# A change to a kernel

A Trainium2 kernel in Tile. Each change is traced through the code before it is run; then its result is given, and at the end why.

## The inputs

From the reference program:

~~~python
D_MODEL = 1024
BATCH = 1
SEQ = 256
DEPTH = 1
A_HEADS = 8
A_KV_HEADS = 2
A_HEAD_DIM = 64
IDX_HEADS = 8
IDX_DIM = 64
TOPK_MAX = 256
B_HEADS = 8
B_HEAD_DIM = 64
A_WIDTH = A_HEADS * A_HEAD_DIM
B_WIDTH = B_HEADS * B_HEAD_DIM
MIX_WIDTH = A_WIDTH + B_WIDTH
A_KV_WIDTH = A_KV_HEADS * A_HEAD_DIM
IDX_Q_WIDTH = IDX_HEADS * IDX_DIM
IN_SPLITS = (A_WIDTH, A_KV_WIDTH, A_KV_WIDTH, IDX_Q_WIDTH, IDX_DIM, IDX_HEADS,
             B_WIDTH, B_WIDTH, B_WIDTH, B_HEADS)
IN_COLS = sum(IN_SPLITS)
Q_BLOCK = 128
N_GROUPS = 4
EXPERTS_PER_GROUP = 8
N_EXPERTS = N_GROUPS * EXPERTS_PER_GROUP
TOPK_EXPERT = 2
D_FF_EXPERT = D_MODEL // 4
N_MOD = 6
EPS = 1e-6
HG_HEADS = 4
HG_KDIM = 128
HG_VDIM = 128
HG_WIDTH = HG_HEADS * HG_KDIM
CHUNK = 32
LRU_WIDTH = 512
LRU_BLOCKS = 8
LRU_BLOCK_DIM = LRU_WIDTH // LRU_BLOCKS
CONV_WIDTH = 4
LRU_C = 8.0
D_MIX = HG_WIDTH + LRU_WIDTH
D_IN = 4 * HG_WIDTH + 2 * LRU_WIDTH
D_FF = -(-8 * D_MODEL // (3 * 256)) * 256
def setup_inputs(seed=0):
    out = dict(first_inputs(seed))
    for name, value in second_inputs(seed + 1).items():
        if name != "x":
            out[name + "_2"] = value
    return out
def setup_inputs(seed=0):
    import zlib
    import numpy as np
    out = dict(_drawn_inputs(seed))
    spreads = {}
    factors = {'g_mix': 2.753,
     'g_out_a': 8.0,
     'g_out_b': 8.0,
     'g_ffn': 7.174,
     'b_group': 8.0,
     'b_router': 8.0,
     'g_final': 15.637,
     'mix_norm_w_2': 3.579,
     'hg_norm_w_2': 24.143,
     'lru_ba_2': 55.975,
     'lru_bx_2': 40.81,
     'ffn_norm_w_2': 13.013,
     'final_norm_w_2': 7.468,
     'conv_b_2': 5.985}
    for name, (base, spread) in spreads.items():
        noise = np.random.default_rng([zlib.crc32(name.encode()), seed]).standard_normal(out[name].shape)
        drawn = base * np.exp(spread * noise) if base else spread * noise
        out[name] = __import__('jax').numpy.asarray(drawn.astype(out[name].dtype))
    for name, factor in factors.items():
        out[name] = (out[name] * factor).astype(out[name].dtype)
    return out
~~~

## The kernel

This version passes the check below. Parts that the changes do not touch are left out, as marked.

~~~python
from contextlib import ExitStack
import concourse.bass as bass
import concourse.tile as tile
from concourse import mybir
from concourse._compat import with_exitstack
FT = mybir.dt.float32
FR = mybir.dt.float32r
BF = mybir.dt.bfloat16
I32 = mybir.dt.int32
AF = mybir.ActivationFunctionType
OP = mybir.AluOpType
AX = mybir.AxisListType
PSUM = bass.MemoryType.PSUM
T = 256
D = 1024
EPS = 1e-6
NEG = -(2.0 ** 100)
GONE = -3.0e38
# ... lines 19 to 30 stand in the diff
    pe, act, dve, pool = nc.tensor, nc.scalar, nc.vector, nc.gpsimd
    def dram(name, off, ap):
        a = A[name]
        return bass.AP(tensor=a.tensor, offset=a.offset + off, ap=ap)
    const = ctx.enter_context(tc.tile_pool(name="const", bufs=1))
    raw = ctx.enter_context(tc.tile_pool(name="raw", bufs=RAW1))
    ps = ctx.enter_context(tc.tile_pool(name="ps", bufs=8, space=PSUM))
    small = ctx.enter_context(tc.tile_pool(name="small", bufs=2))
    def bank(shape, name):
        return ps.tile(shape, FT, name=name, tag="bank")
    RAW = 2048
    trickle = []
    def load(name, shape, *src):
        n = 1
        for s in shape:
            n *= s
        t = raw.tile([128, RAW], FT, name=name, tag="raw")
        v = t[:, :n]
        if len(shape) == 2:
            v = v.rearrange("p (a b) -> p a b", a=shape[0])
        for i, s_ in enumerate(src):
            n = shape[0] // len(src)
            tc.keep_in_program_order(nc.sync.dma_start(v[:, n * i:n * i + n] if len(src) > 1 else v, s_))
        for _ in range(2):
            if trickle:
                dst, src_ = trickle.pop(0)
                tc.keep_in_program_order(nc.sync.dma_start(dst, src_))
# ... lines 58 to 62 left out
    def held(ins):
        if holding:
            tc.keep_in_program_order(ins)
# ... lines 66 to 68 left out
    def hilo(hi, lo, src, eng=dve):
        held(act.activation(hi, src, AF.Copy))
        held(eng.tensor_tensor(lo, src, f32(hi), op=OP.subtract))
    def split(src, name, n, eng=dve):
        hi = spl.tile([128, 1024], FR, name=name + "h", tag="hi")[:, :n]
        lo = spl.tile([128, 1024], FR, name=name + "l", tag="lo")[:, :n]
        hilo(hi, lo, src, eng)
        return hi, lo
    def held_pe(ins):
        if len(holding) > 1:
            tc.keep_in_program_order(ins)
    def mm(o, lhsT, rhs, start, stop):
        held_pe(pe.matmul(o, lhsT, rhs, start=start, stop=stop, skip_group_check=True))
    def warm(n):
        if n:
            p = bank([128, 128], "p_warm")
            for _ in range(n):
                tc.keep_in_program_order(
                    pe.matmul(p, ident, ones, start=True, stop=True, skip_group_check=True))
# ... lines 88 to 94 left out
    act.dma_start(bcol, dram("b_ada", 0, [[8, 128], [D, 6], [1, 8]]))
# ... lines 96 to 98 left out
    def ada_piece(v):
        w = wada.setdefault(v, [])
        q = len(w)
        w.append(load(f"wada{v}_{q}", (2, D), dram("w_ada", 2 * q * 6 * D + v * D,
                                                   [[8 * 6 * D, 128], [6 * D, 2], [1, D]])))
    WIN = 2896
    def win_load(c0, n):
        return [load_cols(f"win{c0}_{k}", "w_in", WIN, c0, n, 4 * k, 4) for k in range(2)]
    xt = const.tile([128, 2, D], FT, name="xt")
    modrow = const.tile([128, 2, D], FT, name="modrow")
# ... lines 109 to 111 left out
    raw2 = pr2.enter_context(tc.tile_pool(name="raw2", bufs=RING.count(2)))
# ... lines 113 to 115 left out
    a0 = p1.enter_context(tc.tile_pool(name="a0", bufs=1, side="right"))
# ... lines 117 to 125 left out
    for _ in range(4):
        ada_piece(0)
    tc.keep_in_program_order(nc.sync.dma_start(xt, dram("x", 0, [[D, 128], [128 * D, 2], [1, D]])))
    for _ in range(4):
        ada_piece(1)
    def small_load(dst, src):
        trickle.append((dst, src))
# ... lines 133 to 152 left out
    small_load(wst[:, 1:5], dram("w_router", 0, [[64, 128], [8 * D, 4], [1, 64]]))
# ... lines 154 to 156 left out
    for half in range(2):
        small_load(modrow[32 * half:32 * half + 1, 0, 0:512],
                          dram("b_ada", 2 * D + 512 * half, [[D, 1], [1, 512]]))
    small_load(modrow[0:1, 1], dram("b_ada", 5 * D, [[D, 1], [1, D]]))
# ... lines 161 to 169 left out
    for name in 'bq bq bk 2 2 bk bv bv 3 5 aq kv 2 2 3 3 aq 3 5 5 5 4 4 4 4'.split():
        if name == "kv":
            w_kv = load_cols("wkv", "w_in", WIN, 512, 256, 0, 8)
        elif name in COLS:
            c0, n = COLS[name]
            k = len(later[name])
            later[name].append(load_cols(f"win{c0}_{k}", "w_in", WIN, c0, n, 4 * k, 4))
        else:
            ada_piece(int(name))
    wo = []
    def wob_load():
        for i in range(2):
            wo.append(load(f"wob{i}", (2, D), dram("w_out", (512 + 256 * i) * D,
                                                  [[D, 128], [128 * D, 2], [1, D]])))
    ORDER = [[4 * q + c for c in range(4)] for q in range(NEXP // 4)]
    loads = [(e, k) for u in ORDER for k in "gud" for e in u]
    W, last = {}, []
    def load_experts(n):
        for _ in range(n):
            if not loads:
                return
            i = len(W)
# ... lines 192 to 198 stand in the diff
            if k == "d" and e in ORDER[-1]:
                last.append((v, name, e))
                if len(last) == 4:
                    for o, w in LAST:
                        for v_, n_, e_ in last:
                            tc.keep_in_program_order(
                                nc.sync.dma_start(v_[:, :, o:o + w],
                                                  dram(n_, e_ * D * 256 + o, [[2048, 128], [D, 2], [1, w]])))
            else:
                tc.keep_in_program_order(
                    nc.sync.dma_start(v, dram(name, e * D * 256, [[2048, 128], [shape[1], shape[0]], [1, shape[1]]])))
            W[e, k] = v
    def woa_load():
        for i in range(2):
            w = raw.tile([128, RAW], FT, name=f"woa{i}", tag="raw")
            v = w[:, :2048].rearrange("p (a b) -> p a b", a=2)
            for g in range(2):
                tc.keep_in_program_order(
                    nc.sync.dma_start(v[64 * g:64 * g + 64],
                                      dram("w_out", (g * 256 + 2 * i * 64) * D, [[D, 64], [64 * D, 2], [1, D]])))
            wo.append(v)
    ident = const.tile([128, 128], FT, name="ident")
    pool.memset(ident, 1.0)
    pool.affine_select(ident, ident, pattern=[[-1, 128]], base=0, channel_multiplier=1,
                       compare_op=OP.is_equal, fill=0.0)
    ident_b = const.tile([128, 128], BF, name="ident_b")
    dve.tensor_copy(ident_b, ident)
# ... lines 226 to 235 left out
    for o in range(2):
        dve.tensor_copy(dup[:, 64 * o:64 * o + 64], ident[:80, 0:64])
    maskb = a1.tile([128, 128], BF, name="maskb")
# ... lines 239 to 241 left out
    negsel = a1.tile([128, 8, 128], BF, name="negsel")
# ... lines 243 to 249 left out
    ali = a1.tile([128, 8, T], BF, name="ali")
# ... lines 251 to 254 left out
    trib = const.tile([128, 128], BF, name="trib")
# ... lines 256 to 258 left out
    oneb = const.tile([128, 128], BF, name="oneb")
# ... lines 260 to 267 left out
    cs = const.tile([128, 8], FT, name="cs")
    dve.tensor_mul(cs, sg, c8)
    csr = a1.tile([128, 8, 32], FT, name="csr")
    dve.tensor_copy(csr, cs[:, :, None].to_broadcast([128, 8, 32]))
    modcol = const.tile([128, 4, 8], FT, name="modcol")
    def ada(v):
# ... lines 274 to 286 left out
        if row:
            m = modrow[:, v // 3]
            dve.tensor_tensor(part, p, m[:, 0:512], op=OP.add)
            for half in range(2):
                p = bank([128, 512], "p_row")
                mm(p, selh[:, half, :], part, True, True)
                act.activation(m[:, 512 * half:512 * half + 512], p, AF.Copy)
        else:
            act.activation(part, p, AF.Copy)
# ... lines 296 to 301 left out
    def gate_row():
        m = modrow[:, 1]
        for q in range(4):
            for jj in range(2):
                w = wada[5][q][:, jj]
                act.activation(w, w, AF.Copy, scale=cs[:, 2 * q + jj:2 * q + jj + 1])
                pool.tensor_tensor(m, m, w, op=OP.add)
            yield
    def gate_row_end():
        m = modrow[:, 1]
        b = [bank([128, 512], "p_row") for _ in range(2)]
        for half in range(2):
            mm(b[half], ones, m[:, 512 * half:512 * half + 512], True, True)
        for half in range(2):
            act.activation(m[:, 512 * half:512 * half + 512], b[half], AF.Copy)
# ... lines 317 to 321 left out
    def rstd_of(ssq, n, name, post=None):
        t = small.tile(list(ssq.shape), FT, name=name + "s", tag="ns")
        held(act.activation(t, ssq, AF.Sqrt, bias=epsc[:, 0:1], scale=1.0 / n))
        r = post if post is not None else small.tile(list(ssq.shape), FT, name=name + "r", tag="nr")
        dve.reciprocal(r, t)
        return r
    def sumsq(src, name, junk):
        s = small.tile([128, 1], FT, name=name)
        act.activation(junk, src, AF.Square, accum_out=s)
        return s
    def transpose_block(src, banks, t):
        for j in range(8):
            pe.transpose(banks[j // 2][:, j % 2, t * 128:t * 128 + 128], src[:, j::8], ident)
    def transposes(src, by_column=False):
        out_ = [bank([128, 2, T], "p_tr") for _ in range(4)]
        if by_column:
            for j in range(8):
                for t in range(2):
                    pe.transpose(out_[j // 2][:, j % 2, t * 128:t * 128 + 128], src[:, t, j::8], ident)
        else:
            for t in range(2):
                transpose_block(src[:, t], out_, t)
        return out_
    def scaled(banks, scale, bias, hi, lo, keep):
        for j in range(8):
            p = banks[j // 2][:, j % 2]
            sc = scale[:, j:j + 1]
            if bias is None:
                act.activation(hi[:, j], p, AF.Copy, scale=sc)
                dve.scalar_tensor_tensor(lo[:, j], p, sc, f32(hi[:, j]), op0=OP.mult, op1=OP.subtract)
            else:
# ... lines 353 to 355 left out
                (dve if j % 2 else pool).tensor_tensor(lo[:, j], full, f32(hi[:, j]), op=OP.subtract)
    xn = prob1.rearrange("p (t a) b -> p t (a b)", t=2)
    g0, g1 = ada(0), ada(1)
    for _ in g0:
        pass
    for t in range(2):
        r = rstd_of(sumsq(xt[:, t], "ss", xn[:, t]), D, "rs")
        dve.tensor_scalar(xn[:, t], xt[:, t], r, None, op0=OP.mult)
    next(g1)
    xTb = [bank([128, 2, T], "p_tr") for _ in range(4)]
# ... lines 366 to 368 left out
    for _ in g1:
# ... lines 370 to 383 left out
    cumR = a1.tile([128, T], BF, name="cumR")
# ... lines 385 to 389 left out
    def proj_fm(w, dst, scale, perm=False):
        banks = []
        for jp in range(4):
            def cut(jp=jp):
                src = w[jp // 2][:, 2 * (jp % 2):2 * (jp % 2) + 2, :]
                if not perm:
                    return split(src.rearrange("p a b -> p (a b)"), "wi", 1024)
                hi = spl.tile([128, 1024], FR, name="wih", tag="hi")
                lo = spl.tile([128, 1024], FR, name="wil", tag="lo")
                for jj in range(2):
                    v = [x[:, jj * 512:jj * 512 + 512].rearrange("p (r g d) -> p r g d", r=4, g=2)
                         for x in (hi, lo)]
                    hilo(v[0], v[1], src[:, jj].rearrange("p (g r d) -> p r g d", g=2, r=4))
                return hi, lo
            def prod(hi, lo, jp=jp):
                if jp == 0:
                    banks.extend(bank([128, 2, T], "p_w") for _ in range(2))
# ... lines 407 to 412 left out
                if jp == 3:
                    for b in range(2):
                        act.activation(dst[:, 2 * b:2 * b + 2], banks[b], AF.Copy, scale=scale)
            yield cut, prod
    def proj_ik():
# ... lines 418 to 423 left out
        def prod(hi, lo):
# ... lines 425 to 427 left out
            act.activation(ikw, p, AF.Copy)
        yield cut, prod
    def proj_bv():
        pvb = []
        for jp in range(4):
# ... lines 433 to 435 left out
            def prod(hi, lo, jp=jp):
                if jp == 0:
                    pvb.extend(bank([128, 512], "p_bv") for _ in range(2))
# ... lines 439 to 444 left out
                if jp == 3:
                    for t in range(2):
                        act.activation(bv[:, t], pvb[t], AF.Copy)
            yield cut, prod
    def proj_kv():
        pk = []
        for jq in range(2):
            def cut(jq=jq):
                return split(w_kv[:, 4 * jq:4 * jq + 4, :].rearrange("p a b -> p (a b)"), "wkv", 1024)
            def prod(hi, lo, jq=jq):
# ... lines 455 to 461 left out
                if jq == 1:
                    act.activation(akv, pk[0], AF.Copy)
            yield cut, prod
    trb, add_outs = [], []
    def turn_x(t):
        b = [bank([128, 4, 128], "p_tr") for _ in range(2)]
        for j in range(8):
            held_pe(pe.transpose(b[j // 4][:, j % 4], xt[:, t, j::8], ident))
# ... lines 470 to 478 left out
    def proj_out(part_, oh, ol, rs):
        acc, kept = [], []
        for r in range(4):
            def cut(r=r):
                return split(wo[2 * part_ + r // 2][:, r % 2], "wo", 1024)
            def prod(hi, lo, r=r):
                if r == 0:
                    acc.extend([bank([128, 512], "p_wo") for _ in range(2)] for _ in range(2))
# ... lines 487 to 513 left out
    def forget():
        p = bank([128, T], "p_dup")
        mm(p, dup, ikw, True, True)
        act.activation(ikT, p, AF.Copy)
        p = bank([128, 2, 80], "p_iwt")
        for t in range(2):
            pe.transpose(p[:, t], ikw[:, t * 128:t * 128 + 128], ident[:80, :80])
# ... lines 521 to 530 left out
        dve.scalar_tensor_tensor(lf, z, 0.0, na, op0=OP.min, op1=OP.subtract)
        yield
        p = bank([8, T], "p_lft")
        for t in range(2):
            pe.transpose(p[:, t * 128:t * 128 + 128], lf[:, t], ident)
# ... lines 536 to 539 left out
        dve.tensor_tensor(rest, cum, cumR[0:8], op=OP.subtract)
        dve.tensor_copy(cumR[32:40], rest)
        dve.tensor_tensor(cumR[64:72], rest, cumR[32:40], op=OP.subtract)
        yield
        p = bank([128, 2, 8], "p_cq")
        for t in range(2):
            pe.transpose(p[:, t], cum[:, t * 128:t * 128 + 128], ident[:8, :8])
# ... lines 547 to 549 left out
    def indexer(t):
# ... lines 551 to 557 left out
        rl = prob1 if t else a0.tile([128, 8, n], FT, name="rl", tag="P0")
        banks = [bank([128, hpb, n], "p_dot") for _ in range(nb)]
# ... lines 560 to 584 left out
        sb = a1.tile([128, n], BF, name=f"selb{t}")
# ... lines 586 to 588 left out
    def attn(kind, t):
# ... lines 590 to 593 left out
        if kind == "a" and t == 0:
            p = bank([128, 2, 128], "p_av")
            for t_ in range(2):
                pe.transpose(p[:, t_], akv[:, 1, t_ * 128:t_ * 128 + 128], ident)
            dve.tensor_copy(av, p)
        banks = [bank([128, hpb, n], "p_sc") for _ in range(nb)]
        for k in range(4):
            for o in range(2):
# ... lines 602 to 604 left out
                if kind == "a":
                    mm(d, aqT[rs_, k, ts], akv[rs_, 0, 0:n], True, False)
                    mm(d, ident_b, ali[:, i, T - n:], False, False)
                    mm(d, ident_b, sel[t], False, True)
                else:
                    mm(d, bqT[rs_, k, ts], bkT[rs_, k, 0:n], True, False)
                    mm(d, negsel[:, 2 * k + o], cumR[:, 0:n], False, False)
                    mm(d[:, ts], ident_b, maskb, False, True)
        P = prob1 if t else a0.tile([128, 8, n], FT, name=kind + "P", tag="P0")
# ... lines 614 to 617 left out
        for i, b in enumerate(banks):
            s = slice(i * hpb, (i + 1) * hpb)
            dve.tensor_reduce(mx[:, s], b, axis=AX.X, op=OP.max)
            if kind == "a":
                dve.tensor_scalar(bias[:, s], mx[:, s], -1.0, None, op0=OP.mult)
            else:
                s_ = cumq[:, t].rearrange("p o k -> p (o k)")[:, s]
                dve.tensor_tensor(mx[:, s], mx[:, s], s_, op=OP.add)
                dve.tensor_tensor(bias[:, s], s_, mx[:, s], op=OP.subtract)
            for k in range(hpb):
                h = i * hpb + k
                act.activation(P[:, h], b[:, k], AF.Exp, bias=bias[:, h:h + 1], accum_out=sm[:, h:h + 1])
            if t == 0 or i % 2:
                yield
        for g in range(2):
            g4 = slice(4 * g, 4 * g + 4)
            dve.reciprocal(rc[:, g4], sm[:, g4])
            dve.tensor_tensor(P[:, g4], P[:, g4], rc[:, g4, None].to_broadcast([128, 4, n]), op=OP.mult)
            yield
        PT = a1.tile([128, t + 1, 8, 128], FT, name=kind + "PT", tag="PT", bufs=1)
        for g in range(2):
            for kb in range(t + 1):
                b = bank([128, 4, 128], "p_pt")
                for i in range(4):
                    pe.transpose(b[:, i], P[:, 4 * g + i, kb * 128:kb * 128 + 128], ident)
                if kb or g:
                    act.activation(PT[:, kb, 4 * g:4 * g + 4], b, AF.Copy)
# ... lines 645 to 679 left out
    def tick(n):
# ... lines 681 to 687 left out
        for _ in range(n):
# ... lines 689 to 706 left out
    st = proj_fm(w_iq, iqT, 1.0)
# ... lines 708 to 711 left out
    def loads1():
        wob_load()
        woa_load()
        load_experts(len(RING) - RING.count(3))
        yield
    def turn_rows():
        p_rows = bank([128, 64], "p_rows")
        pe.transpose(p_rows, rows, ident[:64, :64])
# ... lines 720 to 728 left out
    def router_weights():
# ... lines 730 to 739 left out
        mm(p, rbb, ident[:36, :36], True, True)
# ... lines 741 to 744 left out
    work = {"i": st, "k": proj_ik(), "q": proj_fm(w_bq, bqT, 0.125), "b": proj_fm(w_bk, bkT, 1.0), "v": proj_bv(),
            "a": proj_fm(w_aq, aqT, 0.125, perm=True), "n": proj_kv(), "o": proj_out(0, obT, obL, rsb),
            "F": forget(), "X": indexer(1), "Y": indexer(0), "B": attn("b", 0), "C": attn("b", 1),
            "D": attn("a", 0), "E": attn("a", 1), "2": ada(2), "3": ada(3), "4": ada(4), "5": gate_row(),
            "G": gate_out(0), "H": gate_out(1), "T": turn_rows(), "W": loads1(), "R": rstd_b(), "S": rstd_a(),
            "Z": router_weights()}
    p_ = None
    for c in "iiqikqqFqXFXbbYYbbvY5TXXF22XY25XY5v5vYXYXv2BWBa2aaBYBnGB3BC33CCCC3BCanB3C!CR4D4D4D4E4DDDEoEHoEoDEoDEEESZpppp":
        if c == "!":
            flush()
        elif c == "p":
            if p_ is None:
                p_ = proj_out(1, *oa, rsa)
            main([next(p_)], 0)
        elif c.islower():
            main([next(work[c])], 0)
        else:
            next(work[c])
    assert all(next(g, None) is None for g in work.values())
    assert next(p_, None) is None
    flush()
    oaT, oaL = oa
    rbr = const_["rbr"]
# ... lines 768 to 773 stand in the diff
    iota1 = m1.tile([128, 2 * SLOTS], FT, name="iota1")
    pool.iota(iota1, pattern=[[1, 2 * SLOTS]], base=1, channel_multiplier=0,
              allow_small_or_imprecise_dtypes=True)
    gone = m1.tile([128, 2, NEXP], FT, name="gone", tag="gone")
    selb = m1.tile([128, 2, NEXP], BF, name="selb")
    pos1 = m1.tile([128, 2, NEXP], FT, name="pos1")
    rs2 = m1.tile([128, 2], FT, name="rs2")
    ss2 = m1.tile([128, 2, 2], FT, name="ss2")
    q2 = m1.tile([128, 2], FT, name="q2")
    gmx = m1.tile([128, 2], FT, name="gmx")
# ... lines 784 to 794 stand in the diff
    def square(t, half):
        held(act.activation(xn2[:, t, halves[half]], xt[:, t, halves[half]], AF.Square,
                            accum_out=ss2[:, t, half:half + 1]))
    def rstd(t, step):
        if step == 0:
            held(dve.tensor_scalar(q2[:, t:t + 1], ss2[:, t, 0:1], 1.0 / D, EPS, op0=OP.mult, op1=OP.add))
            held(act.activation(ss2[:, t, 1:2], ss2[:, t, 1:2], AF.Sqrt, bias=q2[:, t:t + 1], scale=1.0 / D))
        else:
            held(dve.reciprocal(rs2[:, t:t + 1], ss2[:, t, 1:2]))
    def normed(t):
        held(act.activation(xn2[:, t], xt[:, t], AF.Copy, scale=rs2[:, t:t + 1]))
    def turned(t, half):
        if half:
            held(act.activation(xh[t][1], trb[t][1], AF.Copy))
        else:
            held(dve.tensor_copy(xh[t][0], trb[t][0]))
    def logits(t):
        lgb[t] = bank([128, 36], "p_lg")
        for j in range(8):
            mm(lgb[t], xh[t][j // 4][:, j % 4], wr[:, j], j == 0, j == 7)
    def groups(t):
        l_ = lg[:, t]
        m_, f_, c_, d_ = gmx[:, t:t + 1], gfi[:, t:t + 1], gsel[:, t, 0], gsel[:, t, 1]
        held(dve.scalar_tensor_tensor(l_, lgb[t], rs2[:, t:t + 1], rbr, op0=OP.mult, op1=OP.add))
        held(dve.tensor_reduce(m_, l_[:, 0:4], axis=AX.X, op=OP.max))
        held(dve.scalar_tensor_tensor(c_, l_[:, 0:4], m_, rev, op0=OP.is_equal, op1=OP.mult))
        held(dve.tensor_reduce(f_, c_, axis=AX.X, op=OP.max))
        held(dve.tensor_scalar(d_, c_, f_, -2.0e38, op0=OP.not_equal, op1=OP.mult))
    def experts(t):
        held(dve.tensor_tensor(le32[:, t].rearrange("p (g e) -> p g e", g=4),
                               lg[:, t, 4:36].rearrange("p (g e) -> p g e", g=4),
                               gsel[:, t, 1, :, None].to_broadcast([128, 4, 8]), op=OP.add))
        held(dve.max(top[:, t], le32[:, t]))
        held(dve.tensor_copy(top2[:, t, 0:2], top[:, t, 0:2]))
        held(dve.match_replace(gone[:, t], top2[:, t], le32[:, t], GONE))
        held(dve.tensor_scalar(selb[:, t], gone[:, t], GONE, None, op0=OP.is_equal))
    def rank(t):
        if t:
            mm(pos_[:, 1], oneb, selb[:, 0], False, False)
        mm(pos_[:, t], trib, selb[:, t], t == 0, True)
    def places(t):
# ... lines 836 to 848 stand in the diff
    rstd(0, 0)
    rstd(0, 1)
    add_out(1, 0)
    turned(0, 0)
    normed(0)
    turned(0, 1)
    add_out(1, 1)
    logits(0)
    trb.append(turn_x(1))
    square(1, 0)
    square(1, 1)
    rstd(1, 0)
    groups(0)
    turned(1, 0)
    turned(1, 1)
    rstd(1, 1)
    normed(1)
    warm(5)
    logits(1)
    experts(0)
    rank(0)
    warm(3)
    places(0)
    gather_t(0)
    warm(2)
    groups(1)
    experts(1)
    rank(1)
    places(1)
    warm(0)
    gather_t(1)
# ... lines 880 to 897 stand in the diff
                j = 4 * jq + jj
                if jj % 2:
                    act.activation(xg[:, j], b[:, jj], AF.Identity, bias=bf_[:, j:j + 1], scale=af[:, j:j + 1])
                else:
                    dve.tensor_scalar(xg[:, j], b[:, jj], af[:, j:j + 1], bf_[:, j:j + 1],
# ... lines 903 to 908 stand in the diff
    counts = m1.tile([128, 2, NEXP], FT, name="counts", tag="gone")[:, 0]
    dve.tensor_copy(counts, p)
    nv = m1.tile([128, 2, 2], FT, name="nv")
    dve.tensor_scalar(nv[:, 0], gmx, -1.0, None, op0=OP.mult)
    dve.tensor_scalar(nv[:, 1], top[:, :, 0], -1.0, None, op0=OP.mult)
    pg = m1.tile([128, 2], FT, name="pg")
    w1 = m1.tile([128, 2], FT, name="w1")
    comb = le32
    for t in range(2):
        act.activation(gsel[:, t, 0], lg[:, t, 0:4], AF.Exp, bias=nv[:, 0, t:t + 1], accum_out=pg[:, t:t + 1])
        act.activation(w1[:, t:t + 1], top[:, t, 1:2], AF.Exp, bias=nv[:, 1, t:t + 1])
        act.activation(comb[:, t], le32[:, t], AF.Exp, bias=nv[:, 1, t:t + 1])
    dve.tensor_scalar(w1, w1, 1.0, None, op0=OP.add)
    dve.tensor_tensor(w1, w1, pg, op=OP.mult)
# ... lines 923 to 928 stand in the diff
    dve.tensor_tensor(top1[:, nu:nu + 1], top1[:, 0:1], top1[:, nu - 1:nu], op=OP.max)
    dve.tensor_scalar(top1[:, nu:nu + 1], top1[:, nu:nu + 1], float(SLOTS), None, op0=OP.add)
    dve.tensor_reduce(top1[:, nu + 1:nu + 2], top1[:, 1:nu + 1], axis=AX.X, op=OP.max)
    cnti = m1.tile([128, nu + 2], I32, name="cnti")
    dve.tensor_copy(cnti, top1)
    class Unit:
        pass
    def gate_up(st, k):
        if k == "g":
            st.b = bank([128, 512], "p_gu")
        o = 0 if k == "g" else 256
        for j in range(8):
            for c, e in enumerate(st.es):
                s0 = SLOTS * c
                mm(st.b[SLOTS * c:SLOTS * c + SLOTS, o:o + 256], XG[st.u][:, j, s0:s0 + SLOTS], W[e, k][:, j],
                   j == 0 and o == 0, j == 7)
    def slots(st):
# ... lines 946 to 964 stand in the diff
        b = bank([128, 2, 128], "p_at")
        for f in range(2):
            pe.transpose(b[:, f, :st.n], st.s[:st.n, f::2], ident[:st.n, :st.n])
        st.aT = m1.tile([128, 2, 128], FT, name="aT", tag="aT", bufs=2)
        act.activation(st.aT[:, :, :st.n], b[:, :, :st.n], AF.Copy)
    def down(st, pieces=HALVES):
        for o, w in pieces:
            hs = slice(o, o + w)
            b = bank([128, 512], "p_dn")[:, :w]
            for f in range(2):
                for c, e in enumerate(st.es):
                    cs_ = slice(SLOTS * c, SLOTS * c + SLOTS)
                    mm(b[cs_], st.aT[:, f, cs_], W[e, "d"][:, f, hs], f == 0, f == 1)
            yf = m1.tile([128, 512], FT, name="yf", tag="yf", bufs=YF)[:st.n, :w]
            held(dve.scalar_tensor_tensor(yf, b[:st.n], st.cs[:st.n], modrow[:st.n, 1, hs], op0=OP.mult, op1=OP.mult))
            st.y[o] = yf
    def scatter(st, pieces=HALVES):
        for o, w in pieces:
            for t in range(2):
                hs = slice(o, o + w)
                b = bank([128, 512], "p_sc")[:, :w]
                mm(b, st.PT[:st.n, t], st.y[o], True, True)
                held(dve.tensor_add(xt[:, t, hs], xt[:, t, hs], b))
    def fallback():
        rv = nc.values_load(cnti[0:1, nu + 1:nu + 2])
        with tc.If(rv > 2 * SLOTS):
            over = m1.tile([128, 2, NEXP], FT, name="over", tag="gone")
            for cap, es in ((1, slice(0, 4)), (2, slice(4, NEXP - 4)), (1, slice(NEXP - 4, NEXP))):
                dve.scalar_tensor_tensor(over[:, :, es], pos1[:, :, es], float(cap * SLOTS), comb[:, :, es],
# ... lines 994 to 1004 stand in the diff
            def quarter(name, e, i, n):
                w = m1.tile([128, 512], FT, name="f_w", tag="yf", bufs=YF).rearrange("p (a b) -> p a b", b=n)
                pool.dma_start(w, dram(name, e * D * 256 + i * 512, [[2048, 128], [n, 512 // n], [1, n]]))
                return w
            for e in range(NEXP):
                b = [bank([128, 512], "f_gu") for _ in range(2)]
                for name, o in (("w_gate", 0), ("w_up", 256)):
                    for i in range(4):
                        w = quarter(name, e, i, 256)
                        for t in range(2):
                            for jj in range(2):
                                j = 2 * i + jj
                                mm(b[t][:, o:o + 256], h2f[j][:, t * 128:t * 128 + 128], w[:, jj],
                                   j == 0 and o == 0, j == 7)
                aT = []
                for t in range(2):
                    s_ = m1.tile([128, 512], FT, name="f_s", tag="yf", bufs=YF)[:, :256]
                    act.activation(s_, b[t][:, 0:256], AF.Silu)
                    dve.scalar_tensor_tensor(s_, s_, over[:, t, e:e + 1], b[t][:, 256:512],
                                             op0=OP.mult, op1=OP.mult)
                    p = bank([128, 2, 128], "f_t")
                    for f in range(2):
                        pe.transpose(p[:, f], s_[:, f::2], ident)
                    aT.append(m1.tile([128, 2, 128], FT, name="f_a", tag="aT", bufs=2))
                    act.activation(aT[t], p, AF.Copy)
                p = [[bank([128, 512], "f_d") for _ in range(2)] for _ in range(2)]
# ... lines 1031 to 1035 left out
                for t in range(2):
                    for half in range(2):
                        hs = slice(half * 512, half * 512 + 512)
                        y_ = m1.tile([128, 512], FT, name="f_y", tag="yf", bufs=YF)
                        dve.tensor_mul(y_, p[t][half], modrow[:, 1, hs])
                        dve.tensor_add(xt[:, t, hs], xt[:, t, hs], y_)
    def norm_row(i, n):
        for half in range(2):
            s = slice(half * 512, half * 512 + 512)
            tc.keep_in_program_order(
                pool.dma_start(modrow[0:1, i, s], dram(n, 512 * half, [[D, 1], [1, 512]])))
# ... lines 1047 to 1049 left out
            act.activation(modrow[:, i, s], p, AF.Copy)
            yield
    def constants2():
# ... lines 1053 to 1056 left out
        dve.tensor_tensor(le[:, 0], lb0, lm, op=OP.subtract)
        dve.tensor_tensor(le[:, 1], lb1, lm, op=OP.subtract)
# ... lines 1059 to 1087 left out
    def prepare(u):
        es = ORDER[u]
        onehot(u, pos1[:, :, es[0]:es[0] + 4], iota1[:, 0:SLOTS])
        gather(u)
    def branch(st):
        rv = nc.values_load(cnti[0:1, st.u:st.u + 1])
        with tc.If(rv > SLOTS):
            x = Unit()
            x.u, x.es, x.n, x.y = NEXP + st.u, st.es, st.n, {}
            onehot(x.u, pos1[:, :, st.es[0]:st.es[0] + 4], iota1[:, SLOTS:])
            gather(x.u)
            gate_up(x, "g")
            gate_up(x, "u")
            silu(x)
            slots(x)
            turn(x)
            down(x)
            scatter(x)
    units = []
    for u, es in enumerate(ORDER):
        st = Unit()
# ... lines 1109 to 1132 stand in the diff
                pool.dma_start(gr[8 * i:8 * i + 8], dram(n, 0, [[128, 8], [1, 128]]))
        if k == 2:
            lb, oml, sp8 = constants2()
            p = bank([128, 24], "p_gg")
            pe.transpose(p, gr, ident[:24, :24])
            gcols = const.tile([128, 24], FT, name="gcols")
            dve.tensor_copy(gcols, p)
            gg = const.tile([128, 8], FT, name="gg")
            dve.tensor_mul(gg, gcols[:, 0:8], gcols[:, 8:16])
            nr = norm_row(0, "g_final")
        if 2 <= k <= 5:
            next(nr)
    pr2.close()
    spl = ctx.enter_context(tc.tile_pool(name="spl3", bufs=3, reuse_waits="tile"))
    xp = ctx.enter_context(tc.tile_pool(name="xp", bufs=2, reuse_waits="tile"))
    s2s = small.tile([128, 2], FT, name="s2s")
    s1s = small.tile([128, 2], FT, name="s1s")
    q = const.tile([128, 2], FT, name="q")
    r12 = const.tile([128, 2], FT, name="r12")
    Xh = xp.tile([128, 8, T], FR, name="Xh", tag="X")
    Xl = xp.tile([128, 8, T], FR, name="Xl", tag="X")
    tc.keep_in_program_order(act.activation(small.tile([128, 1], FT, name="nt"), epsc[:, 0:1], AF.Sqrt))
    def features(src, js, g):
        for j0 in js[::2]:
            n = min(2, js[-1] + 1 - j0)
            p = bank([128, 2, T], "p_tr")
            for t in range(2):
                for j in range(j0, j0 + n):
                    held_pe(pe.transpose(p[:, j - j0, t * 128:t * 128 + 128], src[:, t, 128 * j:128 * j + 128], ident))
            for j in range(j0, j0 + n):
                held(act.activation(Xh[:, j], p[:, j - j0], AF.Copy, scale=g[:, j:j + 1]))
                held(dve.scalar_tensor_tensor(Xl[:, j], p[:, j - j0], g[:, j:j + 1], f32(Xh[:, j]),
                                              op0=OP.mult, op1=OP.subtract))
    def w2_load(c0):
        w = []
        for k in range(2):
            n = 2 if c0 == 512 and k == 0 else 1
            src = [dram("w_in_2", (4 * k + 4 * i // n) * 128 * 3072 + c0,
                        [[3072, 128], [128 * 3072, 4 // n], [1, 512]]) for i in range(n)]
            w.append(load(f"w2_{c0}_{k}", (4, 512), *src))
# ... lines 1173 to 1177 left out
    def fm2(w, done, on_pool=()):
        banks = []
        for jp in range(4):
            def prod(hi, lo, jp=jp):
                if jp == 0:
                    banks.extend(bank([128, 2, T], "p_w2") for _ in range(2))
# ... lines 1184 to 1192 left out
    st = fm2(w_f, lambda b: fbanks.extend(b), (0,1,))
# ... lines 1194 to 1209 left out
    b1 = p3.enter_context(tc.tile_pool(name="b1", bufs=1, reuse_waits="tile"))
    wo2 = {i: load(f"wo2_{i}", (2, D), dram("w_out_2", 256 * i * D, [[D, 128], [128 * D, 2], [1, D]]))
           for i in (2, 3, 0, 1)}
    DFF = 2816
    wffn = []
    for fg in range(11):
        src = [[2 * DFF, 128], [128 * 2 * DFF, 8], [1, 256]]
        wffn.append((load(f"wgt{fg}", (8, 256), dram("w_gate_up_2", 256 * fg, src)),
                     load(f"wup{fg}", (8, 256), dram("w_gate_up_2", DFF + 256 * fg, src)),
                     load(f"wdn{fg}", (2, D), dram("w_down_2", 256 * fg * D, [[D, 128], [128 * D, 2], [1, D]]))))
    def tm2(w, done, on_pool=()):
        banks = []
        for jp in range(4):
            def prod(hi, lo, jp=jp):
                if jp == 0:
                    banks.extend(bank([128, 512], "p_w2") for _ in range(2))
# ... lines 1226 to 1251 left out
    def decay():
# ... lines 1253 to 1273 left out
        dve.tensor_tensor(ks.rearrange("p h (c s) -> p (h c) s", s=32),
                          b3[:, :, 31:32].to_broadcast([128, 32, 32]), b3, op=OP.subtract)
# ... lines 1276 to 1288 left out
    def after_v(banks):
        for t in range(2):
            act.activation(v_[:, t], banks[t], AF.Copy, scale=r12[:, t:t + 1])
    scT = b1.tile([128, 2, 4, 128], FT, name="scT")
    kst = b1.tile([128, 2, 4, 128], FT, name="kst")
    def chunks():
# ... lines 1295 to 1298 left out
        for t in range(2):
            ts = slice(t * 128, t * 128 + 128)
            b = bank([128, 4, 128], "p_ks")
            for h in range(4):
                pe.transpose(b[:, h], ks[:, h, ts], ident)
            act.activation(kst[:, t], b, AF.Copy)
# ... lines 1305 to 1387 left out
    def hg_out():
        qd, sg2 = HG["qd"], HG["sg"]
        for t in range(2):
# ... lines 1391 to 1403 left out
            dve.tensor_reduce(s4, o_, axis=AX.X, op=OP.add)
# ... lines 1405 to 1411 left out
        for t in range(2):
            ts = slice(t * 128, t * 128 + 128)
            b = bank([128, 4, 128], "p_ot")
            for h in range(4):
                pe.transpose(b[:, h], HG["og", t][:, h], ident)
            ot = b1.tile([128, 4, 128], FT, name="ot", tag="tm", bufs=3)
            act.activation(ot, b, AF.Copy, scale=col("hg_norm_w_2"))
# ... lines 1419 to 1422 left out
    def out2():
# ... lines 1424 to 1436 left out
        for n_, c in enumerate((4, 5, 6, 7, 0, 1, 2, 3)):
            def prod(hi, lo, n_=n_, c=c):
                if n_ == 0:
                    acc.extend([bank([128, 512], "p_acc") for _ in range(2)] for _ in range(2))
# ... lines 1441 to 1452 left out
    def gate_up2(fg):
        banks = []
        n_ = 0
        for jq in range(2):
            for k in range(2):
                def prod(hi, lo, jq=jq, k=k, n_=n_):
                    if n_ == 0:
                        banks.extend(bank([128, 2, T], "p_gu") for _ in range(2))
# ... lines 1461 to 1466 left out
                    if n_ == 3:
                        for fi in range(2):
                            sl = b1.tile([128, T], FT, name="sl2", tag="sl2", bufs=2)
                            dve.tensor_tensor(sl, banks[fi][:, 0], rB5, op=OP.mult)
                            act.activation(sl, sl, AF.Silu)
                            dve.tensor_tensor(sl, sl, banks[fi][:, 1], op=OP.mult)
                            a_ = b1.tile([128, 2, T], FR, name="a_", tag="tm", bufs=3)
                            hilo(a_[:, 0], a_[:, 1], sl)
# ... lines 1475 to 1479 left out
    def down2(fg):
        for fi in range(2):
            def prod(hi, lo, fi=fi):
                f = 2 * fg + fi
                if f == 0:
                    acc2.extend([bank([128, 512], "p_acc") for _ in range(2)] for _ in range(2))
# ... lines 1486 to 1493 left out
    def over_tokens(r, rB=None):
        d = b1.tile([128, 2, 128], FT, name="diag", tag="tm", bufs=3)
        for t in range(2):
            dve.tensor_scalar(d[:, t], ident, r[:, t:t + 1], None, op0=OP.mult)
# ... lines 1498 to 1501 left out
        held(act.activation(rB, p, AF.Copy))
# ... lines 1503 to 1505 left out
    def stats():
# ... lines 1507 to 1514 left out
        act.activation(q, q, AF.Sqrt, bias=epsc[:, 1:2], scale=1.0 / D)
        act.activation(r1, s1s, AF.Sqrt, bias=epsc[:, 0:1], scale=1.0 / D)
# ... lines 1517 to 1545 left out
    work = {"f": st, "q": fm2(w_q, after_q), "x": fm2(w_x, after_x), "l": fm2(w_lg, after_lg),
            "v": tm2(w_v, after_v), "g": tm2(w_g, after_g), "w": out2(),
            "S": stats(), "D": decay(), "L": lru(), "C": chunks(), "O": lru_out(), "H": hg_out(),
# ... lines 1549 to 1555 left out
    assert all(next(g, None) is None for g in work.values())
    Xh = xp.tile([128, 8, T], FR, name="Xh", tag="X")
    Xl = xp.tile([128, 8, T], FR, name="Xl", tag="X")
# ... lines 1559 to 1561 left out
    def stats5():
        jk = b1.tile([128, 7, 512], FT, name="jk", tag="SS").rearrange("p a b -> p (a b)")
        for t in range(2):
            act.activation(jk[:, t * D:t * D + D], xt[:, t], AF.Square, accum_out=q[:, t:t + 1])
            yield
        act.activation(q, q, AF.Sqrt, bias=epsc[:, 0:1], scale=1.0 / D)
# ... lines 1568 to 1570 left out
    st = gate_up2(0)
# ... lines 1572 to 1595 left out
    tc.keep_in_program_order(act.activation(small.tile([128, 1], FT, name="nt"), epsc[:, 0:1], AF.Sqrt))
# ... lines 1597 to 1602 left out
    def rstd(t):
        held(dve.tensor_scalar(q[:, t:t + 1], ss[:, t, 0:1], 1.0 / D, EPS, op0=OP.mult, op1=OP.add))
        r = ss[:, t, 1:2]
        held(act.activation(r, r, AF.Sqrt, bias=q[:, t:t + 1], scale=1.0 / D))
# ... lines 1607 to 1609 left out
    def times_r(t, half):
        held(act.activation(og_[:, t, half], og_[:, t, half], AF.Copy, scale=ss[:, t, 1:2]))
    def store(t, half, eng):
        tc.keep_in_program_order(eng.dma_start(
            bass.AP(tensor=out.tensor, offset=out.offset + t * 128 * D + half * 512, ap=[[D, 128], [1, 512]]),
# ... lines 1615 to 1638 left out
def kernel(**inputs):
# ... lines 1640 to 1645 left out
    for name in _INS:
        a = np.ascontiguousarray(inputs[name])
        arrays[f"in_{name}_dram"] = a
        A[name] = nc.dram_tensor(f"in_{name}_dram", a.shape, mybir.dt.from_np(a.dtype),
                                 kind="ExternalInput").ap()
    out = nc.dram_tensor("out_0_dram", (1, T, D), FT, kind="ExternalOutput").ap()
# ... lines 1652 to 1655 left out
~~~

## The check

Each version is built for the chip and then run in the instruction-level simulator with its race detector on. The run must end, and the outputs must be finite and agree with the reference within bounds. A version can fail by a data race, a semaphore race, a deadlock, NaN or inf, wrong values, a read of memory that it has not written, or a refusal by the build. The simulator fills memory that was never written with NaN and refuses most reads of bytes that still belong to an earlier tile. Tile gives a tile its slot at its first write; tiles of one tag take their slots in the order in which the code first writes them, while other ready work may be reordered; a deadlock over slots is found when the kernel is built. The race detector takes semaphore waits and drains, with what follows from them, as order. Queue order serves between TensorE's matmuls and transposes, except in the row-tile case below; on another engine it does not order a compute instruction's write after an earlier compute instruction's read, whatever the distance. It also counts as data races, when nothing orders them, two engines on one PSUM bank and 32-partition quadrant, reads included; two matmuls from different row tiles of one tiling mode into one bank and quadrant; and two Pool instructions in which different Q7 cores both read or both write the same 16 partitions, the cores being counted from each operand's start partition. A wait on an engine's compute instruction covers its earlier compute instructions. Most reads of SBUF or PSUM bytes last written under another tensor's name are refused, padding included.

## Change 1, to the kernel above

~~~diff
--- before.py
+++ after.py
@@ -19,12 +19,11 @@
 SLOTS = 32
 NEXP = 32
 YF = 2
-XGB = 1
+XGB = 2
 RAW1 = 11
 HALVES = ((0, 512), (512, 512))
 LAST = ((0,512),(512,384),(896,128))
-RING = [1, 1, 2, 2, 1, 1, 1, 1, 1, 2, 1, 1, 2, 2, 1, 1, 3, 3, 3, 3, 3, 3]
-RING2 = [1, 1, 2, 2, 1, 1, 1, 1, 1, 2, 1, 1, 2, 2, 1, 1, 3, 3, 3, 3, 3, 3]
+RING = [1, 1, 2, 2, 1, 1, 1, 1, 1, 2, 1, 1, 2, 2, 1, 1, 3, 3, 3, 3, 3]
 @with_exitstack
 def tile_block(ctx: ExitStack, tc: tile.TileContext, A, out):
     nc = tc.nc
@@ -192,7 +191,7 @@
             e, k = loads.pop(0)
             name = {"g": "w_gate", "u": "w_up", "d": "w_down"}[k]
             shape = (2, D) if k == "d" else (8, 256)
-            n = RING[i] if i < len(RING) else RING2[(i - len(RING)) % len(RING2)]
+            n = RING[i % len(RING)]
             pool_, tag = (raw, "raw") if n == 1 else (raw2, "raw2") if n == 2 else (raw3, "raw3")
             t = pool_.tile([128, RAW], FT, name=f"e{k}", tag=tag)
             v = t.rearrange("p (a b) -> p a b", a=shape[0])
@@ -768,6 +767,7 @@
     p1.close()
     m1 = p2.enter_context(tc.tile_pool(name="m1", bufs=1, side="right", reuse_waits="tile"))
     raw3 = p2.enter_context(tc.tile_pool(name="raw3", bufs=RING.count(3), side="right", reuse_waits="tile"))
+    xn2 = raw3.tile([128, RAW], FT, name="xn2", tag="raw3").rearrange("p (t d) -> p t d", t=2)
     load_experts(RING.count(3))
     lg = m1.tile([128, 2, 36], FT, name="lg")
     le32 = m1.tile([128, 2, NEXP], FT, name="le32", tag="le32")
@@ -784,11 +784,11 @@
     gsel = m1.tile([128, 2, 2, 4], FT, name="gsel")
     gfi = m1.tile([128, 2], FT, name="gfi")
     top = m1.tile([128, 2, 8], FT, name="top")
-    xn2 = m1.tile([128, 2, D], FT, name="xn2", tag="xn2")
+    xn3 = m1.tile([128, 3, 2, 8, 128], BF, name="xn3")
     xh = [m1.tile([128, 8, 128], FT, name="h2", tag="xg", bufs=XGB).rearrange("p (a j) n -> p a j n", a=2),
           [m1.tile([128, 4, 128], FT, name="h2", tag="yf", bufs=YF) for _ in range(2)]]
     xh[0] = [xh[0][:, 0], xh[0][:, 1]]
-    P0 = m1.tile([128, 2, 4, SLOTS], FT, name="Pq", tag="Pq", bufs=2)
+    P0 = m1.tile([128, 2, 4, SLOTS], FT, name="P0", tag="sl")
     pos_ = bank([128, 2, NEXP], "p_pos")
     halves = [slice(0, 512), slice(512, 1024)]
     lgb = [None, None]
@@ -836,13 +836,22 @@
         held(dve.scalar_tensor_tensor(pos1[:, t], pos_[:, t], 1.0, selb[:, t], op0=OP.add, op1=OP.mult))
         held(dve.tensor_tensor(P0[:, t], iota1[:, None, 0:SLOTS].to_broadcast([128, 4, SLOTS]),
                                pos1[:, t, 0:4, None].to_broadcast([128, 4, SLOTS]), op=OP.is_equal))
-    PP, XG = {0: P0.rearrange("p t e s -> p t (e s)")}, {}
+    PP, XG = {}, {}
+    P0f = P0.rearrange("p t e s -> p t (e s)")
     xgb = [bank([128, 4, 128], "p_xg") for _ in range(2)]
     def gather_t(t):
-        gather_mm(0, xgb, t, 128)
-    def gather_mm(u, banks, t, n):
         for j in range(8):
-            mm(banks[j // 4][:, j % 4], xn2[:, t, j::8], PP[u][:, t], t == 0 and j % 4 == 0, t == 1)
+            mm(xgb[j // 4][:, j % 4], xn2[:, t, j::8], P0f[:, t], t == 0 and j % 4 == 0, t == 1)
+    def gather_mm(u, banks, t):
+        for j in range(8):
+            for i in range(3):
+                mm(banks[j // 4][:, j % 4], xn3[:, i, t, j], PP[u][:, t],
+                   t == 0 and j % 4 == 0 and i == 0, t == 1 and i == 2)
+    def cut3(src, parts):
+        act.activation(parts[0], src, AF.Copy)
+        dve.tensor_tensor(src, src, parts[0], op=OP.subtract)
+        act.activation(parts[1], src, AF.Copy)
+        dve.tensor_tensor(parts[2], src, parts[1], op=OP.subtract)
     holding += [True, True]
     square(0, 0)
     square(0, 1)
@@ -880,18 +889,18 @@
     del holding[:]
     def onehot(u, pos, slot):
         n = pos.shape[2]
-        P = m1.tile([128, 2, 4, SLOTS], FT, name="Pq", tag="Pq", bufs=2)[:, :, 0:n]
+        P = m1.tile([128, 2, 4, SLOTS], BF, name="Pq", tag="Pq", bufs=2)[:, :, 0:n]
         for t in range(2):
             dve.tensor_tensor(P[:, t], slot[:, None, :].to_broadcast([128, n, SLOTS]),
                               pos[:, t, :, None].to_broadcast([128, n, SLOTS]), op=OP.is_equal)
         PP[u] = P.rearrange("p t e s -> p t (e s)")
     def gather(u, banks=None):
-        n = PP[u].shape[2]
+        n = 4 * SLOTS
         xg = m1.tile([128, 8, 128], FT, name="xg", tag="xg", bufs=XGB)[:, :, 0:n]
         if not banks:
             banks = [bank([128, 4, 128], "p_xg")[:, :, 0:n] for _ in range(2)]
             for t in range(2):
-                gather_mm(u, banks, t, n)
+                gather_mm(u, banks, t)
         for jq in range(2):
             b = banks[jq]
             for jj in range(4):
@@ -903,6 +912,9 @@
                                       op0=OP.mult, op1=OP.add)
         XG[u] = xg
     gather(0, xgb)
+    onehot(0, pos1[:, :, 0:4], iota1[:, 0:SLOTS])
+    for t in range(2):
+        cut3(xn2[:, t].rearrange("p (n j) -> p j n", j=8), [xn3[:, i, t] for i in range(3)])
     p = bank([128, NEXP], "p_cnt")
     mm(p, oneb, selb[:, 0], True, False)
     mm(p, oneb, selb[:, 1], False, True)
@@ -923,6 +935,12 @@
     dve.reciprocal(w1, w1)
     for t in range(2):
         dve.scalar_tensor_tensor(comb[:, t], comb[:, t], w1[:, t:t + 1], selb[:, t], op0=OP.mult, op1=OP.mult)
+    comb3 = m1.tile([128, 2, NEXP, 3], BF, name="comb3")
+    crest = m1.tile([128, 2, NEXP], FT, name="crest")
+    dve.tensor_copy(comb3[:, :, :, 0], comb)
+    dve.tensor_tensor(crest, comb, comb3[:, :, :, 0], op=OP.subtract)
+    dve.tensor_copy(comb3[:, :, :, 1], crest)
+    dve.tensor_tensor(comb3[:, :, :, 2], crest, comb3[:, :, :, 1], op=OP.subtract)
     nu = len(ORDER)
     top1 = m1.tile([128, nu + 2], FT, name="top1")
     dve.tensor_reduce(top1[:, 0:nu], counts.rearrange("p (u e) -> p u e", u=nu), axis=AX.X, op=OP.max)
@@ -946,19 +964,18 @@
         P = PP[st.u]
         b = bank([128, 2, 128], "p_pw")
         for t in range(2):
-            pe.transpose(b[:st.n, t], P[:, t], ident)
+            mm(b[:st.n, t], P[:, t], ident_b, t == 0, t == 1)
         st.PT = m1.tile([128, 2, 128], FT, name="PTs", tag="PTs", bufs=2)
         act.activation(st.PT[:st.n], b[:st.n], AF.Copy)
-        b = bank([128, 1], "p_cs")
+        b = bank([128, 3], "p_cs")
         for t in range(2):
             for c, e in enumerate(st.es):
                 s0 = SLOTS * c
-                w = comb[:, t, e:e + 1]
-                mm(b[SLOTS * c:SLOTS * c + SLOTS], P[:, t, s0:s0 + SLOTS], w, t == 0, t == 1)
+                mm(b[SLOTS * c:SLOTS * c + SLOTS], P[:, t, s0:s0 + SLOTS], comb3[:, t, e], t == 0, t == 1)
         st.cs = m1.tile([128, 1], FT, name="cslot", bufs=2)
-        dve.tensor_copy(st.cs[:st.n], b[:st.n])
+        dve.tensor_reduce(st.cs[:st.n], b[:st.n], axis=AX.X, op=OP.add)
     def silu(st):
-        st.s = m1.tile([128, 256], FT, name="sl")
+        st.s = m1.tile([128, 256], FT, name="sl", tag="sl")
         act.activation(st.s[:st.n], st.b[:st.n, 0:256], AF.Silu)
         dve.tensor_tensor(st.s[:st.n], st.s[:st.n], st.b[:st.n, 256:512], op=OP.mult)
     def turn(st):
@@ -994,11 +1011,12 @@
                                          op0=OP.is_gt, op1=OP.mult)
             banks = [bank([128, 2, T], "p_tr") for _ in range(4)]
             for t in range(2):
-                transpose_block(xn2[:, t], banks, t)
-            h2f = m1.tile([128, 4, T], FT, name="f_h", tag="xg", bufs=XGB)
-            h2f = [h2f[:, j] for j in range(4)]
-            for tag in ("Pq", "PTs"):
-                h2f += [m1.tile([128, T], FT, name="f_h", tag=tag, bufs=2) for _ in range(2)]
+                for j in range(8):
+                    for i in range(3):
+                        mm(banks[j // 2][:, j % 2, t * 128:t * 128 + 128], xn3[:, i, t, j], ident_b,
+                           t == 0 and j % 2 == 0 and i == 0, t == 1 and i == 2)
+            h2f = [m1.tile([128, 4, T], FT, name="f_h", tag="xg", bufs=XGB) for _ in range(2)]
+            h2f = [h[:, j] for h in h2f for j in range(4)]
             for j in range(8):
                 dve.tensor_scalar(h2f[j], banks[j // 2][:, j % 2], af[:, j:j + 1], bf_[:, j:j + 1],
                                   op0=OP.mult, op1=OP.add)
@@ -1109,24 +1127,31 @@
         st.u, st.es, st.n, st.y = u, es, SLOTS * len(es), {}
         units.append(st)
     for k, st in enumerate(units):
+        free = 0 < k < nu - 1
+        n = len(st.es)
         gate_up(st, "g")
-        load_experts(len(st.es))
+        if not free:
+            load_experts(n)
         gate_up(st, "u")
-        load_experts(len(st.es))
+        if not free:
+            load_experts(n)
         silu(st)
         if k == 0:
             gate_row_end()
+        if k < nu - 1:
+            prepare(k + 1)
         slots(st)
         turn(st)
-        if 0 < k < nu - 1:
-            branch(st)
         if st is not units[-1]:
             down(st)
-            load_experts(len(st.es))
+            if not free:
+                load_experts(n)
             scatter(st)
-            if k == 0:
+            if free:
+                branch(st)
+                load_experts(3 * n)
+            if k == 3:
                 fallback()
-            prepare(k + 1)
         if k == 0:
             gr = modrow[0:24, 0, 0:128]
             for i, n in enumerate(("g_final", "mix_norm_w_2", "ffn_norm_w_2")):
~~~

### Trace

1. The hunks, in order.
 - Constants: `XGB` goes from 1 to 2. `RING` loses one `3`, so it has 21 entries, five of them 3. `RING2` goes.
 - `load_experts`: the pool is picked by `RING[i % len(RING)]`.
 - `xn2` becomes a tile of `raw3`, tag `raw3`, named just before `load_experts(RING.count(3))`.
 - `xn3` (bf16, three parts) is added in `m1`. The old `xn2` tag goes, and `P0` moves to tag `sl`.
 - Gather: block 0 uses `xn2` and `P0f`. Other blocks use `xn3` and bf16 `Pq`. `cut3` fills `xn3`.
 - `onehot(0, ...)` and `cut3` run after `gather(0, xgb)`.
 - `comb3` and `crest` are added, and `slots` takes its weight through three bf16 columns.
 - `fallback` rebuilds the transposed rows from `xn3` into two `xg` tiles.
 - Unit loop: `prepare(k + 1)` comes before `slots`, `branch` after `scatter`, and `fallback` at k = 3.

2. Space. `raw3` shrinks by 8192 bytes per partition, and the old `xn2` frees 8192. Added are `xn3` 3·2·8·128·2 = 12288, one more `xg` 4096, `comb3` 384 and `crest` 256. Two `Pq` slots fall from 1024 to 512, saving 1024. `P0` now shares the 1024 bytes of `sl`. The net is 17024 − 17408 = −384 bytes. No overflow arises here, setting aside padding.

3. Ring indices. `loads1` calls `load_experts(len(RING) - RING.count(3))` = 21 − 5 = 16, so i = 0..15, pools 1 and 2 only. The call after `raw3` is created takes i = 16..20, all five `3` entries. The next, i = 21, gives `RING[0]` = 1. No tile of `raw3` is requested before the pool exists.

4. Slots of tag `raw3`. The pool has `bufs=RING.count(3)` = 5. Its first users are `xn2` and five expert tiles, six in all. Question: which of the six goes without a slot at first?
 The line `xn2 = raw3.tile(...)` only names the tile. A slot is given at the first write. The first write of `xn2` is in `square`: `act.activation(xn2[:, t, halves[half]], xt[:, t, halves[half]], AF.Square, ...)`, called by `square(0, 0)` after `holding += [True, True]`. Between the `tile()` call and that line, the diff's lines and the left-over block of small `m1` tiles hold no write of `xn2`.
 `load_experts(5)` stands directly after the `tile()` call. Each trip issues `nc.sync.dma_start(v, dram(...))`, the first write of its tile. None of the five is a down weight of `ORDER[-1]`, so none is postponed into `last`.
 In code order, then, the first writes of the tag are i = 16, 17, 18, 19, 20, then `xn2`. The five DMAs fill all five slots, and `xn2` is sixth.

5. Question: can one of the five be released before `xn2` is written? `loads` runs by unit: 4 gates, 4 ups, 4 downs, 12 per unit. i = 12..15 are the gates of unit 1, i = 16..19 its ups (experts 4..7), and i = 20 the down weight of expert 4.
 The ups are read in `gate_up(st, "u")` for k = 1: `mm(st.b[...], XG[st.u][:, j, s0:s0 + SLOTS], W[e, k][:, j], ...)`. That needs `XG[1]`, from `prepare(1)` through `gather_mm`, which reads `xn3`. `xn3` is written by `cut3` from `xn2`. `PP[1]` too rests on `pos1`, reached through `rs2` and `ss2`, and `ss2` is the accumulator output of the same `square` instructions.
 The down of expert 4 is read by `down` of unit 1, later still.
 So `xn2` waits for a slot held by an expert tile, that tile is held until unit 1's matmuls, and those need `xn2`. The cycle closes.

6. Could reordering break it? First writes of one tag keep code order, so `xn2` cannot pass i = 16..20, and the DMAs are also fixed by `tc.keep_in_program_order`. Their readers cannot move ahead, because the dependency is through data. The DMAs themselves need only `raw3` memory left by `p1.close()` and the sync queue, so they do take the slots. If the slot were taken at the `tile()` call, i = 20 would merely wait for `cut3`; that is not the rule given.

7. Other tags. `P0` at tag `sl` is written before unit 0's `silu`, and its last read is `gather_t(1)`, earlier in the code. That closes.
 `xg` has two slots. At k = 1..6 `prepare(k + 1)` takes one while `XG[k]` holds the other. `branch` comes after `gate_up(k)` has read `XG[k]`, so its own `xg` fits.
 `fallback` at k = 3 makes two `f_h` tiles of `[128, 4, T]`, 4096 bytes each, both read through all experts. `XG[4]` is already written by `prepare(4)` and is read only in unit 4, after the block. The first `f_h` can follow `XG[3]` or the branch's tile. The second needs `XG[4]`'s slot while the block stands earlier in the code. This is a second likely cycle, unless unit 4's `gate_up` is moved ahead of the conditional block.

8. Operands. `gather_mm` is bf16 by bf16 into fp32 PSUM. `start` is on i = 0, j % 4 == 0, t = 0 of each bank only; the other columns find cleared bits and overwrite, as the Trainium skill's PSUM page describes for `first_mm` over a whole bank. `slots` uses the same idiom with `t == 0` for `b[:st.n, t]`, and disjoint quadrants for the three-column `p_cs`. `cut3` has `xn3[:, i, t]` as [128, 8, 128], matching the `p j n` view, and three bf16 parts hold nearly all of an fp32 mantissa. `comb3` is complete before `slots`. No fault here.

9. Weighing. The certain fault is the `raw3` cycle of steps 4 and 5, which holds on every schedule and is met before any unit runs. The `xg` cycle in `fallback` is the same class and comes later. Numbers, banks and space show nothing earlier. The forecast is a deadlock over slots, found when the kernel is built.

Verdict before the run: it deadlocks (chance of passing: 5 in 100).

### Result

The version deadlocked.

~~~text
DeadlockException: Deadlock detected!
Tile xn2_1840 (needed by I-1873, InstActivation from kernel.py::796) is waiting for a slot of tag 'raw3' of pool 'raw3' (bufs=5); all of that tag's slots are held by ed_1849, eu_1841, eu_1843, eu_1845, eu_1847.
Tile ed_2062 (needed by I-2063, InstDMACopy from kernel.py::208) is waiting for a slot of tag 'raw' of pool 'raw' (bufs=11); all of that tag's slots are held by ed_1045, ed_1049, ed_1051, eg_1029, eg_1031, eg_1057, eg_1059, eu_1037, eu_1039, eu_1041, eu_1043.
If the tiles on a line above must be live at the same time, raise bufs= for their tag or give some of them another tag.
  line 1677, in kernel: with tile.TileContext(nc) as tc:
~~~

## Trying a fix

Steps 4 and 5 found it: `xn2_1840` lacks a `raw3` slot because four `eu` tiles and `ed_1849` hold all five. The fifth load must follow `cut3`, `xn2`'s last use. Step 7's likely `xg` cycle is mended too: `fallback` goes before `prepare(4)`.

~~~diff
--- before.py
+++ after.py
@@ -769,5 +769,5 @@
     raw3 = p2.enter_context(tc.tile_pool(name="raw3", bufs=RING.count(3), side="right", reuse_waits="tile"))
     xn2 = raw3.tile([128, RAW], FT, name="xn2", tag="raw3").rearrange("p (t d) -> p t d", t=2)
-    load_experts(RING.count(3))
+    load_experts(RING.count(3) - 1)
     lg = m1.tile([128, 2, 36], FT, name="lg")
     le32 = m1.tile([128, 2, NEXP], FT, name="le32", tag="le32")
@@ -916,4 +916,5 @@
     for t in range(2):
         cut3(xn2[:, t].rearrange("p (n j) -> p j n", j=8), [xn3[:, i, t] for i in range(3)])
+    load_experts(1)
     p = bank([128, NEXP], "p_cnt")
     mm(p, oneb, selb[:, 0], True, False)
@@ -1139,4 +1140,6 @@
         if k == 0:
             gate_row_end()
+        if k == 3:
+            fallback()
         if k < nu - 1:
             prepare(k + 1)
@@ -1151,6 +1154,4 @@
                 branch(st)
                 load_experts(3 * n)
-            if k == 3:
-                fallback()
         if k == 0:
             gr = modrow[0:24, 0, 0:128]
~~~

Four ups leave the fifth `raw3` slot for `xn2`; load 20 takes it after `cut3`, before unit 1 needs it. Later loads keep their indices, each reusing the slot of the tile 21 earlier. At k = 3, after `gate_up` and `silu`, both `xg` slots can serve `f_h`. No tile is added. What remains uncertain is the bf16 arithmetic, left-out lines and how `st.s`, live across the conditional block, is scheduled. Chance of passing: 77 in 100.

The patched version passed the check.

The pass confirms the `raw3` cure. The patch cures the fault rather than quieting the check; it was not run on a chip. "must follow `cut3`" holds for the transfer, which has to wait for the slot; in code order the slot rule asks only that the fifth load stand after `xn2`'s first write, in `square(0, 0)`. That placement was not tried. Given up: `prepare(4)` ahead of the conditional block. The `fallback` move was not tested alone, so its need is unproven.

## Why change 1 failed

The deciding rule is that a tile takes its slot at its first write, in code order, and not at the `tile()` call. The statement of the check gives it, and the run agrees. In the earlier passing kernel `xn2` had an `m1` tag of its own, and the six expert tiles of `raw3` had six slots, so no load could keep `xn2` waiting.

On a chip. The build stops while the instructions are being ordered, so no program exists and nothing reaches a chip.

The trace in hindsight. The forecast was right: step 4 decided it and step 5 closed the cycle. Step 3's i = 21 in pool 1 fits `ed_2062`, and step 2's −384 bytes recounts. Step 6's claim that the DMAs take the slots is confirmed by the holders. Step 7's `fallback` doubt was never reached by the failing run, whose message lists only `raw3` and `raw` waits. The patched version avoids that arrangement: `fallback()` comes after `gate_up` has read `XG[3]` and before `prepare(4)` writes `XG[4]`, so both `xg` slots can serve `f_h`.

To carry over. When a tile is moved into a tag that other tiles share, count the slots against first writes in code order, not `tile()` calls, and check whether the last uses of the tiles that hold the slots depend on the tile left waiting.
